# Even and odd mixer layers: attention, convolutions, state-space scan, 512 tokens

A Trainium2 kernel in Tile, and a series of changes to it. Each change is traced through the code, then its result is given.

The kernel runs two layers over 512 tokens of width 1024: an even layer with latent attention and a gated 31-tap convolution, then an odd layer with a bidirectional state-space scan and short convolutions. Projections split each fp32 operand into a high and a low part and accumulate three products per tile in PSUM, with weights prefetched by the `Weights` class. ScalarE does the activations and many PSUM copies, VectorE the fused elementwise work and GpSimd the SBUF-only side work. SBUF pages come from pool tags such as `keep` and `att`, PSUM banks from the four tags in `banks`, and the even pool is closed before the odd pool opens. Tile orders engines and DMAs from the tracked reads and writes and gives each tile its slot at its first write.

## The inputs

The reference program's inputs, by name, type and shape:

~~~text
x: float32 [1, 512, 1024]
norm_e: float32 [1, 1024]
w_in_e: float32 [1, 1024, 4768]
w_uq: float32 [1, 384, 1536]
q_norm: float32 [1, 384]
w_ukv: float32 [1, 256, 2048]
kv_norm: float32 [1, 256]
conv_a_w: float32 [1, 31, 1024]
conv_a_b: float32 [1, 1024]
ln_a_g: float32 [1, 1024]
ln_a_b: float32 [1, 1024]
w_out_e: float32 [1, 2048, 1024]
norm_o: float32 [1, 1024]
w_in_o: float32 [1, 1024, 6192]
conv_c_w: float32 [1, 5, 2560]
conv_c_b: float32 [1, 2560]
dt_bias_f: float32 [1, 24]
dt_bias_b: float32 [1, 24]
a_log_f: float32 [1, 24]
a_log_b: float32 [1, 24]
d_skip: float32 [1, 24]
ssd_norm: float32 [1, 1536]
conv_d_w: float32 [1, 3, 512]
w_out_o: float32 [1, 2048, 1024]
final_norm: float32 [1024]
~~~

## The kernel

This version passes the check below.

~~~python
from contextlib import ExitStack
import concourse.bass as bass
import concourse.tile as tile
from concourse import mybir
F32 = mybir.dt.float32
F32R = mybir.dt.float32r
I32 = mybir.dt.int32
BF16 = mybir.dt.bfloat16
AF = mybir.ActivationFunctionType
ALU = mybir.AluOpType
AX = mybir.AxisListType
PSUM = bass.MemoryType.PSUM
P = 128
S = 512
NT = 4
D = 1024
KT = 8
EPS = 1e-6
HEADS = 16
QK = 96
NOPE = 64
ROPE = 32
HD = 64
GRP = 4
HPG = 6
GW = 384
SH = 24
PC = {}
_o = 0
for _n, _w in (("q_norm", 3), ("kv_norm", 2), ("conv_a_w", 8 * 31), ("conv_a_b", 8),
               ("ln_g", 8), ("ln_b", 8), ("conv_c_w", 20 * 5), ("conv_c_b", 20),
               ("ssd_norm", 12), ("conv_d_w", 4 * 3)):
    PC[_n] = (_o, _w)
    _o += _w
NPC = _o
RC = {}
_o = 0
for _n, _w in (("dt_bias", 48), ("a_log", 48), ("d_skip", 24)):
    RC[_n] = (_o, _w)
    _o += _w
NRC = _o
KC = {}
_o = 0
for _n, _w in (("ident", 128), ("mask_f", 128), ("mask_b", 128), ("cos", 4 * 32), ("sin", 4 * 32)):
    KC[_n] = (_o, _w)
    _o += _w
NKC = _o
def conv_ranges(k):
    r = []
    for j in range(k):
        d = j - k // 2
        if d == 0:
            continue
        lo, hi = max(0, -d), min(S, S - d)
        r.append((j, slice(lo, hi), slice(lo + d, hi + d)))
    return r
EARLY = ("qkv", "a", "g", "uq", "uv", "uk", "zb", "za")
class Weights:
    def __init__(self, tc, pool, slabs, ahead, raw_bufs, bufs):
        self.tc, self.pool, self.slabs = tc, pool, slabs
        self.ahead, self.raw_bufs, self.bufs = ahead, raw_bufs, bufs
        self.ready, self.i = [], 0
    def _prepare(self):
        nc = self.tc.nc
        key, ap, kt, n = self.slabs[self.i]
        eng = nc.vector if key in EARLY or key in ("oe", "oo") and self.i % 2 else nc.gpsimd
        self.i += 1
        raw = self.pool.tile([P, 1152], F32, name="w_raw", tag="w_raw", bufs=self.raw_bufs)[:, :kt * n]
        nc.sync.dma_start(raw, ap)
        hi = self.pool.tile([P, 1152], F32R, name="w_hi", tag="w_hi", bufs=self.bufs)[:, :kt * n]
        lo = self.pool.tile([P, 1152], F32R, name="w_lo", tag="w_lo", bufs=self.bufs)[:, :kt * n]
        nc.scalar.copy(hi, raw)
        eng.tensor_tensor(lo, raw, hi.bitcast(F32), op=ALU.subtract)
        v = lambda t: t.rearrange("p (k n) -> p k n", k=kt)
        self.ready.append((key, v(hi), v(lo)))
    def fetch(self, n):
        while self.i < len(self.slabs) and len(self.ready) < n:
            self._prepare()
    def next(self, key):
        self.fetch(self.ahead + 1)
        k, hi, lo = self.ready.pop(0)
        assert k == key, (k, key)
        return hi, lo
OUT_E = (list(range(8)), [4, 5, 6, 7, 0, 1, 2, 3])
def even_tiles():
    out = ["a", "g", "a", "g", "up0", "uk"]
    for p in range(8):
        out += ["uk"] * (p < 7)
        out += (["a", "g"] if p < 6 else ["za", "za"]) + ["zb"]
        if p % 2 and p < 7:
            out.append("up%d" % ((p + 1) // 2))
    return out + ["za"] * 4
def weight_slabs(A):
    out = []
    def block(key, ap, n, step):
        for k0 in range(0, ap.shape[1], step):
            k1 = min(k0 + step, ap.shape[1])
            out.append((key, ap[:, k0:k1, :].rearrange("p k n -> p (k n)"), k1 - k0, n))
    for b in range(2):
        k0 = 0
        for kt in ((2, 3, 3), (3, 3, 2))[b]:
            out.append(("qkv", A["w_qkv"][b, :, k0:k0 + kt].rearrange("p k n -> p (k n)"), kt, 336))
            k0 += kt
    up = lambda g: (out.append(("uq", A["w_uq"][g], 3, 384)), out.append(("uv", A["w_uv"][g], 2, 256)))
    n = pair = 0
    for key in even_tiles():
        if key[:2] == "up":
            up(int(key[2:]))
        elif key == "uk":
            out.append((key, A["w_uk"][pair], 2, 128))
            pair += 1
        else:
            out.append((key, A["w_cm_e"][n], 8, 128))
            n += 1
    for h in range(2):
        out.extend(("oe", A["w_out_e"][h, i], 2, 512) for i in OUT_E[h])
    n = 0
    for kind, i in ODD_TILES:
        if kind != "z":
            out.append((kind, A["w_cm_o"][n], 8, 128))
            n += 1
        elif i:
            block("z", A["w_z"][i - 1], 384, 3)
        else:
            block("z", A["w_z0"], 432, 2)
    for h in range(2):
        out.extend(("oo", A["w_out_o"][h, i], 2, 512) for i in range(8))
    return out
def odd_tiles():
    group = lambda g: [("C", g), ("B", g), ("x", 3 * g), ("x", 3 * g + 1), ("x", 3 * g + 2)]
    short = lambda i: [("h", i), ("gc", i), ("gb", i), ("zd", i)]
    z = [("z", g) for g in range(4)]
    return z + group(0) + group(1) + short(0) + group(2) + short(1) + group(3) + short(2) + short(3)
ODD_TILES = odd_tiles()
def trunk(ctx, tc, A, out, dbg=None):
    nc = tc.nc
    V, G, SC, T = nc.vector, nc.gpsimd, nc.scalar, nc.tensor
    cp = ctx.enter_context(tc.tile_pool(name="const", bufs=1))
    wp = ctx.enter_context(tc.tile_pool(name="wts", bufs=1))
    wd = ctx.enter_context(tc.tile_pool(name="wide", bufs=1))
    dr = ctx.enter_context(tc.tile_pool(name="dr", bufs=1, space=bass.MemoryType.DRAM))
    bg = ctx.enter_context(tc.tile_pool(name="big", bufs=1))
    layer = ExitStack()
    pg = layer.enter_context(tc.tile_pool(name="even", bufs=1, reuse_waits="tile"))
    ps = ctx.enter_context(tc.tile_pool(name="ps", bufs=1, space=PSUM))
    banks = {"acc": 3, "cv": 1, "sb": 2, "tp": 2}
    npage = {"keep": 16, "att": 21, "keys": 4}
    def page(name, tag, dt=F32):
        return pg.tile([P, S], dt, name=name, tag=tag, bufs=npage[tag])
    def wide(name):
        return wd.tile([P, D], F32, name=name, tag="wide", bufs=4)
    def small(shape, name, bufs=2, dt=F32):
        return cp.tile(shape, dt, name=name, tag=name, bufs=bufs)
    def row(name):
        r = cp.tile([P, D], F32, name="gain", tag="gain", bufs=1)
        nc.sync.dma_start(r, A[name])
        return r
    def bank(tag):
        return ps.tile([P, S], F32, name=tag, tag=tag, bufs=banks[tag])
    def four(which):
        tags = [t for t in banks for _ in range(banks[t])]
        return tags[:4] if which == 0 else tags[4:]
    ne = cp.tile([P, KT], F32, name="ne")
    nc.sync.dma_start(ne, A["ne"])
    warm = cp.tile([P, 1], F32, name="warm")
    V.memset(warm, 0.0)
    SC.activation(warm, warm, AF.Tanh)
    W = Weights(tc, wp, weight_slabs(A), ahead=1, raw_bufs=2, bufs=3)
    kc = cp.tile([P, NKC], F32, name="kc")
    pc = cp.tile([P, NPC], F32, name="pc")
    rc = cp.tile([P, NRC], F32, name="rc")
    def pcs(name, i=None):
        o, w = PC[name]
        return pc[:, o:o + w] if i is None else pc[:, o + i:o + i + 1]
    def kcs(name):
        o, w = KC[name]
        return kc[:, o:o + w]
    ident = kcs("ident")
    def rsqrt(dst, v, n):
        y, t, p, w = (small([P, 8], nm)[:, :n] for nm in ("rs_y", "rs_t", "rs_p", "rs_w"))
        def square_v(o, a):
            if n == 1:
                V.tensor_scalar(o, a, a, v, op0=ALU.mult, op1=ALU.mult)
            else:
                V.tensor_tensor(o, a, a, op=ALU.mult)
                V.tensor_tensor(o, o, v, op=ALU.mult)
        V.tensor_scalar(y.bitcast(I32), v.bitcast(I32), -0.5, float(0x5f3759df), op0=ALU.mult, op1=ALU.add)
        square_v(t, y)
        V.scalar_tensor_tensor(p, t, -10.0 / 3, t, op0=ALU.add, op1=ALU.mult)
        V.scalar_tensor_tensor(w, p, 5.0, y, op0=ALU.add, op1=ALU.mult)
        square_v(t, w)
        V.tensor_scalar(t, t, -27.0 / 1024, 9.0 / 16, op0=ALU.mult, op1=ALU.add)
        V.tensor_tensor(dst, t, w, op=ALU.mult)
    def mean_eps(v, ss, n, eps=EPS):
        V.tensor_scalar(v, ss, 1.0 / n, eps, op0=ALU.mult, op1=ALU.add)
    def split_psum(hi, lo, src, gain=None):
        if gain is None:
            SC.copy(hi, src)
            V.tensor_tensor(lo, src, hi.bitcast(F32), op=ALU.subtract)
        else:
            SC.activation(hi, src, AF.Copy, scale=gain)
            V.scalar_tensor_tensor(lo, src, gain, hi.bitcast(F32), op0=ALU.mult, op1=ALU.subtract)
    def transposed(blocks, tag="tp", rows=P):
        tp = bank(tag)
        for j, b in enumerate(blocks):
            T.transpose(tp[:rows, j * P:(j + 1) * P], b, ident)
        return tp[:rows, :]
    def halves_square(part, x, h):
        j = small([P, S], "junk", bufs=1, dt=BF16)
        SC.activation(j, x[:, h * S:(h + 1) * S], AF.Square, accum_out=part[:, h:h + 1])
        if h == 0:
            mean_eps(part[:, 2:3], part[:, 0:1], D)
        else:
            V.tensor_scalar(part[:, 3:4], part[:, 1:2], 1.0 / D, part[:, 2:3], op0=ALU.mult, op1=ALU.add)
    def rstd(x=None, part=None):
        r = small([P, 1], "rstd", bufs=4)
        if part is None:
            part = small([P, 4], "part", bufs=4)
            for h in range(2):
                halves_square(part, x, h)
        rsqrt(r, part[:, 3:4], 1)
        return r
    def big(name):
        return bg.tile([P, KT, S], F32R, name=name, tag="big", bufs=2)
    def normT(x_tiles, gain, parts, tags):
        hi, lo = big("xT_hi"), big("xT_lo")
        for t in range(NT):
            r, tt = rstd(x_tiles[t], parts[t]), slice(t * P, (t + 1) * P)
            for h in range(2):
                c, hh, kk = page("xn", "keep"), slice(h * S, (h + 1) * S), slice(4 * h, 4 * h + 4)
                V.scalar_tensor_tensor(c, x_tiles[t][:, hh], r, gain[:, hh], op0=ALU.mult, op1=ALU.mult)
                tp = transposed([c[:, k * P:(k + 1) * P] for k in range(4)], tags[t % 2][h])
                split_psum(hi[:, kk, tt], lo[:, kk, tt], tp.rearrange("p (k l) -> p k l", k=4))
        return [hi[:, k] for k in range(KT)], [lo[:, k] for k in range(KT)]
    def mm_cm(key, xT, kk=KT):
        wh, wl = W.next(key)
        a = bank("acc")
        xh, xl = xT
        seq = [p for k in range(kk) for p in ((wh[:, k], xh[k]), (wh[:, k], xl[k]))]
        seq += [(wl[:, k], xh[k]) for k in range(kk)]
        for n, (l, r) in enumerate(seq):
            T.matmul(a, l, r, start=n == 0, stop=n == 3 * kk - 1)
        return a
    def mm_tm(key, xT, nslabs, n, tags, last=1):
        xh, xl = xT
        accs = [bank(t) for t in tags] if nslabs > 1 else [None] * NT
        steps, k0 = [], 0
        for s in range(nslabs):
            w = W.next(key)
            steps.append((k0, *w))
            k0 += w[0].shape[1]
            if nslabs - last <= s < nslabs - 1:
                continue
            for t in range(NT):
                if accs[t] is None:
                    accs[t] = bank(tags[t])
                tt = slice(t * P, (t + 1) * P)
                for i, (k1, wh, wl) in enumerate(steps):
                    kk = range(wh.shape[1])
                    seq = [(x[k1 + k][:, tt], wh[:, k]) for k in kk for x in (xh, xl)]
                    seq += [(xh[k1 + k][:, tt], wl[:, k]) for k in kk]
                    end = s == nslabs - 1 and i == len(steps) - 1
                    for c, (l, r) in enumerate(seq):
                        T.matmul(accs[t][:, :n], l, r, start=k1 == 0 and c == 0, stop=end and c == len(seq) - 1)
                if s == nslabs - 1:
                    yield t, accs[t]
            steps = []
    def gate(dst, z):
        SC.activation(dst, z, AF.Tanh, scale=0.5)
        V.scalar_tensor_tensor(dst, dst, 1.0, z, op0=ALU.add, op1=ALU.mult)
    def split_pages(src, new, pair=None):
        hs, ls = [], []
        for n, o in enumerate(src):
            hi, lo = (b[:, n] for b in pair) if pair and n < KT else (new(), new())
            SC.copy(hi, o)
            (V if n % 3 else G).tensor_tensor(lo, o, hi.bitcast(F32), op=ALU.subtract)
            hs.append(hi)
            ls.append(lo)
        return hs, ls
    xg = [], []
    xt = []
    for k in range(KT):
        if k % 3 == 1:
            W.fetch(1 + k // 3)
        xt.append(page("xt", "att"))
        nc.sync.dma_start(xt[k], A["xT"][k])
        hi, lo = page("xg_hi", "keep", F32R), page("xg_lo", "keep", F32R)
        split_psum(hi, lo, xt[k], ne[:, k:k + 1])
        xg[0].append(hi)
        xg[1].append(lo)
    W.fetch(4)
    x_t = []
    for t in range(NT):
        x_t.append(wide("x_t"))
        nc.sync.dma_start(x_t[t], A["x"][t * P:(t + 1) * P, :])
    for d, n in ((kc, "kc"), (pc, "pc"), (rc, "rc")):
        nc.sync.dma_start(d, A[n])
    ss2, r4 = small([P, NT, 2], "ss2", bufs=1), small([P, NT], "r4", bufs=1)
    for t in range(NT):
        for h in range(2):
            j = small([P, S], "junk", bufs=1, dt=BF16)
            SC.activation(j, x_t[t][:, h * S:(h + 1) * S], AF.Square, accum_out=ss2[:, t, h:h + 1])
    ms = small([P, 4], "ss")
    V.tensor_tensor(ms, ss2[:, :, 0], ss2[:, :, 1], op=ALU.add)
    mean_eps(ms, ms, D)
    rsqrt(r4, ms, NT)
    qkv = [wide("qkv")[:, :672] for _ in range(NT)]
    for b in range(2):
        for t, a in mm_tm("qkv", xg, 3, 336, four(b)):
            SC.activation(qkv[t][:, b * 336:(b + 1) * 336], a[:, :336], AF.Copy, scale=r4[:, t:t + 1])
    rd = dr.tile([NT, P], F32, name="rd")
    nc.sync.dma_start(rd.rearrange("t q -> q t"), r4)
    rb = page("rb", "att")
    nc.sync.dma_start(rb, rd.rearrange("(o t) q -> o (t q)", o=1).broadcast_to([P, S]))
    xT = [], []
    xh, xl = big("xT_hi"), big("xT_lo")
    for k in range(KT):
        V.scalar_tensor_tensor(xt[k], xt[k], ne[:, k:k + 1], rb, op0=ALU.mult, op1=ALU.mult)
        SC.copy(xh[:, k], xt[k])
        (V if k % 2 else G).tensor_tensor(xl[:, k], xt[k], xh[:, k].bitcast(F32), op=ALU.subtract)
        xT[0].append(xh[:, k])
        xT[1].append(xl[:, k])
    cos, sin = (kcs(n).rearrange("p (t d) -> p t d", t=4) for n in ("cos", "sin"))
    def rope(dst, src, shape, c, s, name, G=V):
        tmp = pg.tile(shape, F32, name="rope_" + name, tag="rope_" + name, bufs=2)
        ix = (slice(None),) * (len(shape) - 1)
        a, b = ix + (slice(0, 16),), ix + (slice(16, 32),)
        G.tensor_tensor(tmp[a], src[b], s[a], op=ALU.mult)
        G.tensor_tensor(tmp[b], src[a], s[b], op=ALU.mult)
        G.tensor_tensor(dst, src, c, op=ALU.mult)
        G.tensor_tensor(dst, dst, tmp, op=ALU.add)
    kr = pg.tile([P, NT, 96], F32, name="kr")
    G.memset(kr[:, :, :ROPE], 0.0)
    cT = {}
    for nm, o, w in (("q_norm", 0, 384), ("kv_norm", 384, 256)):
        ss = small([P, 4], "ss")
        rs = small([P, 4], "rs")
        for t in range(NT):
            j = small([P, S], "junk", bufs=1, dt=BF16)
            SC.activation(j[:, :w], qkv[t][:, o:o + w], AF.Square, accum_out=ss[:, t:t + 1])
        mean_eps(ss, ss, w)
        rsqrt(rs, ss, 4)
        for t in range(NT):
            V.tensor_scalar(qkv[t][:, o:o + w], qkv[t][:, o:o + w], rs[:, t:t + 1], None, op0=ALU.mult)
        his, los = [], []
        for k in range(w // P):
            tp = transposed([qkv[t][:, o + k * P:o + (k + 1) * P] for t in range(NT)])
            hi, lo = page("cT_hi", "att", F32R), page("cT_lo", "att", F32R)
            split_psum(hi, lo, tp, pcs(nm, k))
            his.append(hi)
            los.append(lo)
        cT[nm] = (his, los)
    for t in range(NT):
        rope(kr[:, t, ROPE:NOPE], qkv[t][:, 640:672], [P, ROPE], cos[:, t], sin[:, t], "k")
        V.tensor_copy(kr[:, t, NOPE:], kr[:, t, ROPE:NOPE])
    cw = pg.tile([P, 8, 31], F32, name="cw")
    G.tensor_scalar(cw.rearrange("p a b -> p (a b)"), pcs("conv_a_w"), 0.5, 0.0, op0=ALU.mult, op1=ALU.add)
    lg = cp.tile([P, 4, 8], F32, name="lg")
    for i, (nm, f) in enumerate((("ln_g", 0.5), ("ln_b", 0.5), ("ln_g", 0.25), ("ln_b", 0.25))):
        G.tensor_scalar(lg[:, i], pcs(nm), f, 0.0, op0=ALU.mult, op1=ALU.add)
    taps31 = conv_ranges(31)
    def glu():
        pa, pgt = mm_cm("a", xT), mm_cm("g", xT)
        ut = page("u", "keep")
        SC.activation(ut, pgt, AF.Tanh, scale=0.5)
        V.scalar_tensor_tensor(ut, ut, 1.0, pa, op0=ALU.add, op1=ALU.mult)
        return ut
    SIDE = (14, 16, 13, 17, 12, 18, 11, 19)
    def conv31(ct, ut):
        c, w = bank("cv"), pg.tile([P, D], F32, name="side", tag="side", bufs=1)
        side, t = w[:, :S], w[:, S:]
        wt = lambda j: cw[:, ct, j:j + 1]
        SC.activation(c, ut, AF.Identity, scale=wt(15), bias=pcs("conv_a_b", ct))
        taps = {j: (o, i) for j, o, i in taps31}
        for n, j in enumerate(SIDE):
            o, i = taps.pop(j)
            if n == 0:
                G.memset(side[:, 0:1], 0.0)
                G.tensor_scalar(side[:, o], ut[:, i], wt(j), 0.0, op0=ALU.mult, op1=ALU.add)
            else:
                G.tensor_scalar(t[:, o], ut[:, i], wt(j), 0.0, op0=ALU.mult, op1=ALU.add)
                G.tensor_tensor(side[:, o], side[:, o], t[:, o], op=ALU.add)
        for j, (o, i) in taps.items():
            V.scalar_tensor_tensor(c[:, o], ut[:, i], wt(j), c[:, o], op0=ALU.mult, op1=ALU.add)
        cs = pg.tile([P, S], F32, name="cs", tag="cs", bufs=1)
        SC.copy(cs, c)
        G.tensor_tensor(ut, cs, side, op=ALU.add)
    QS = float(QK) ** -0.5
    cb = lambda c: c.rearrange("p t (o i d) -> p t o i d", o=1, i=1).broadcast_to([P, NT, 2, 2, ROPE])
    cosb, sinb = cb(cos), cb(sin)
    keys = [[page("k_t", "keys", F32R) for part in range(2)] for j in range(2)]
    tp = transposed([kr[:, t] for t in range(NT)], "tp", 96)
    for j, r in enumerate((slice(NOPE, 96), slice(0, NOPE))):
        split_psum(*(k[r] for k in keys[j]), tp[r])
    QR, KR = (slice(0, 96), slice(64, 192)), (slice(0, 96), slice(0, 128))
    def up_proj():
        q_tm = pg.tile([P, NT, 2, 192], F32, name="q_tm", tag="m6", bufs=2)
        v_tm = pg.tile([P, NT, 256], F32, name="v_tm", tag="v", bufs=2)
        for t, a in mm_tm("uq", cT["q_norm"], 1, 384, ("acc",) * 4):
            SC.activation(q_tm[:, t].rearrange("p j d -> p (j d)"), a[:, :384], AF.Copy, scale=QS)
            qr = q_tm[:, t, :, NOPE:2 * NOPE].rearrange("p j (i d) -> p j i d", i=2)
            rope(qr, qr, [P, 2, 2, ROPE], cosb[:, t], sinb[:, t], "q")
        for t, a in mm_tm("uv", cT["kv_norm"], 1, 256, ("acc",) * 4):
            SC.copy(v_tm[:, t], a[:, :256])
        return q_tm, v_tm
    def up_keys():
        a = mm_cm("uk", cT["kv_norm"], 2)
        for j, r in enumerate((slice(0, NOPE), slice(NOPE, P))):
            split_psum(*(k[r] for k in keys[j]), a[r])
    def probs(q_tm, n, j, sums):
        r = KR[j]
        tp = transposed([q_tm[:, t, n, QR[j]] for t in range(NT)], "tp", r.stop)
        qh, ql = page("qk_hi", "att", F32R)[r], page("qk_lo", "att", F32R)[r]
        split_psum(qh, ql, tp)
        kh, kl = (k[r] for k in keys[j])
        pr = []
        for q in range(NT):
            s = bank("sb")
            qs = slice(q * P, (q + 1) * P)
            for n, (l, r) in enumerate(((qh, kh), (qh, kl), (ql, kh))):
                T.matmul(s, l[:, qs], r, start=n == 0, stop=n == 2)
            mx = small([P, 1], "mx", bufs=4)
            V.tensor_reduce(mx, s, axis=AX.X, op=ALU.max, negate=True)
            p = page("p", "att")
            SC.activation(p, s, AF.Exp, bias=mx, accum_out=sums[:, q:q + 1])
            pr.append(p)
        return pr
    sd = dr.tile([8, 2, NT, P], F32, name="sums_d")
    def inverse(p, sums):
        V.tensor_scalar(sums, sums, 2.0, None, op0=ALU.mult)
        V.reciprocal(sums, sums)
        nc.sync.dma_start(sd[p].rearrange("h t q -> q h t"), sums)
        inv = page("inv", "att")
        for j in range(2):
            row = sd[p, j].rearrange("(o t) q -> o (t q)", o=1)
            nc.sync.dma_start(inv[j * HD:(j + 1) * HD], row.broadcast_to([HD, S]))
        return inv
    def turn(prs, k):
        pts = []
        for pr in prs:
            tp = transposed([pr[q][:, k * P:(k + 1) * P] for q in range(NT)])
            pt = page("pt", "att")
            (V.tensor_copy if len(pts) else SC.copy)(pt, tp)
            pts.append(pt)
        return pts
    def weigh(prs, allp, v_tm, h0):
        o = bank("acc")
        def mms(k):
            for j, pt in enumerate(allp[k]):
                T.matmul(o[j * HD:(j + 1) * HD], v_tm[:, k, (h0 + j) * HD:(h0 + j + 1) * HD], pt,
                         start=k == 0, stop=k == NT - 1, skip_group_check=True)
        for k in range(NT):
            if k + 2 < NT:
                allp.append(turn(prs, k + 2))
            mms(k)
        return o
    oT = [None] * 16
    u = [glu(), glu()]
    def gate_a(ct):
        z = mm_cm("za", xT)
        oT[8 + ct] = page("oT", "keep")
        gate(oT[8 + ct], z)
    nxt = up_proj()
    up_keys()
    for p in range(8):
        h0 = 2 * (p % 2)
        if h0 == 0:
            q_tm, v_tm = nxt
        sums = small([P, 2, 4], "sums", bufs=2)
        prs = [probs(q_tm, p % 2, j, sums[:, j]) for j in range(2)]
        inv = inverse(p, sums)
        if p < 7:
            up_keys()
        if p < 6:
            u.append(glu())
        else:
            gate_a(2 * p - 12)
            gate_a(2 * p - 11)
        allp = [turn(prs, k) for k in range(2)]
        z = mm_cm("zb", xT)
        if p % 2 == 0:
            pair = wide("oT").rearrange("p (j s) -> p j s", j=2)
        oT[p] = pair[:, p % 2]
        gate(oT[p], z)
        V.tensor_tensor(oT[p], oT[p], inv, op=ALU.mult)
        if p % 2 and p < 7:
            nxt = up_proj()
        o = weigh(prs, allp, v_tm, h0)
        V.tensor_tensor(oT[p], o, oT[p], op=ALU.mult)
    for ct in range(8):
        conv31(ct, u[ct])
    gate_a(4)
    gate_a(5)
    ob = split_pages(oT[:8], lambda: page("o_s", "att", F32R))
    st = [small([P, 2, 6], "bn", bufs=4) for _ in range(NT)]
    for h in range(2):
        for t in range(NT):
            tp = transposed([u[h * 4 + j][:, t * P:(t + 1) * P] for j in range(4)], "tp")
            V.bn_stats(st[t][:, h], tp)
    mv = small([P, NT, 2], "mv", bufs=1)
    rs = small([P, 2, 4], "rs2", bufs=1)
    for t in range(NT):
        V.bn_aggr(mv[:, t], st[t])
    ve = small([P, 4], "ve")
    V.tensor_scalar(ve, mv[:, :, 1], EPS, None, op0=ALU.add)
    rsqrt(rs[:, 0], ve, 4)
    V.tensor_tensor(rs[:, 1], mv[:, :, 0], rs[:, 0], op=ALU.mult)
    ld = dr.tile([2, NT, P], F32, name="ln_d")
    nc.sync.dma_start(ld.rearrange("h t q -> q h t"), rs)
    lb = [page("ln_b", "keys") for _ in range(2)]
    for h in range(2):
        nc.sync.dma_start(lb[h], ld[h].rearrange("(o t) q -> o (t q)", o=1).broadcast_to([P, S]))
    gate_a(6)
    gate_a(7)
    for ct in range(8):
        th, v, y = page("ln_th", "att"), page("ln_v", "att"), u[ct]
        V.tensor_tensor(y, y, lb[0], op=ALU.mult)
        V.tensor_tensor(y, y, lb[1], op=ALU.subtract)
        SC.activation(th, y, AF.Tanh, bias=lg[:, 1, ct:ct + 1], scale=lg[:, 0, ct:ct + 1])
        SC.activation(v, y, AF.Identity, bias=lg[:, 3, ct:ct + 1], scale=lg[:, 2, ct:ct + 1])
        V.scalar_tensor_tensor(v, th, 1.0, v, op0=ALU.add, op1=ALU.mult)
        G.tensor_tensor(oT[8 + ct], oT[8 + ct], v, op=ALU.mult)
    oh, ol = (a + b for a, b in zip(ob, split_pages(oT[8:], None, (big("o_hi"), big("o_lo")))))
    x1 = []
    for t in range(NT):
        x1.append(wide("x1"))
        nc.sync.dma_start(x1[t], A["x"][t * P:(t + 1) * P, :])
    parts = [small([P, 4], "part", bufs=4) for _ in range(NT)]
    for h in range(2):
        c = slice(h * S, (h + 1) * S)
        o = [[p[2 * i + j] for i in OUT_E[h] for j in range(2)] for p in (oh, ol)]
        for t, a in mm_tm("oe", o, 8, 512, four(h), 2 if h else 1):
            V.tensor_tensor(x1[t][:, c], a, x1[t][:, c], op=ALU.add)
            halves_square(parts[t], x1[t], h)
    if dbg == "even":
        for t in range(NT):
            nc.sync.dma_start(out[t * P:(t + 1) * P, :], x1[t])
        layer.close()
        return
    x1d = dr.tile([S, D], F32, name="x1d")
    for t in range(NT):
        nc.sync.dma_start(x1d[t * P:(t + 1) * P, :], x1[t])
    xT = normT(x1, row("norm_o"), parts, (("cv", "acc"), ("acc", "acc")))
    layer.close()
    pg = ctx.enter_context(tc.tile_pool(name="odd", bufs=1, reuse_waits="tile"))
    npage = {"keep": 4}
    def bc(col, n, w):
        return col.rearrange("p (n o) -> p n o", o=1).broadcast_to([P, n, w])
    def over_t(row, n):
        return row.rearrange("p (o n) -> p o n", o=1).broadcast_to([P, NT, n])
    NH = 2 * SH
    def one(shape, name, dt=F32):
        return pg.tile(shape, dt, name=name)
    def tmp(name, tag, bufs, shape=(P, S), dt=F32):
        return pg.tile(list(shape), dt, name=name, tag=tag, bufs=bufs)
    def prow(nm):
        return rc[:, RC[nm][0]:RC[nm][0] + RC[nm][1]]
    zg = [tmp("zg", "zg", GRP, (P, NT, GW)) for _ in range(GRP)]
    dtr = one([P, NT, NH], "dtr")
    taps5, taps3 = conv_ranges(5), conv_ranges(3)
    def conv5(key, i, c):
        z = mm_cm(key, xT)
        w = lambda j: pc[:, PC["conv_c_w"][0] + i * 5 + j:PC["conv_c_w"][0] + i * 5 + j + 1]
        d = tmp("c5t", "c5", 3)
        SC.activation(c, z, AF.Identity, scale=w(2), bias=pcs("conv_c_b", i))
        for j, o, ii in taps5:
            V.scalar_tensor_tensor(c[:, o], z[:, ii], w(j), c[:, o], op0=ALU.mult, op1=ALU.add)
        SC.activation(d, c, AF.Tanh, scale=0.5)
        V.scalar_tensor_tensor(c, d, 1.0, c, op0=ALU.add, op1=ALU.mult)
    oF = [None] * 16
    c4 = lambda t: t.rearrange("p (c l) -> p c l", c=NT)
    inp = [dict() for _ in range(GRP)]
    sc = {}
    def channel_tile(kind, i):
        if kind == "z":
            n = GW if i else GW + NH
            for t, a in mm_tm("z", xT, 3 if i else 4, n, four(1 - i % 2)):
                if not i:
                    V.tensor_tensor(dtr[:, t], a[:, GW:GW + NH], prow("dt_bias"), op=ALU.add)
                gate(zg[i][:, t], a[:, :GW])
        elif kind == "C":
            inp[i]["C"] = tmp("CT", "CT", 2)
            conv5("C", 16 + i, inp[i]["C"])
            inp[i]["x"] = tmp("xs", "xs", 2, (P, NT, GW))
        elif kind == "B":
            bt = tmp("BT", "BT", 1)
            conv5("B", 12 + i, bt)
            tp = transposed([bt[:, t * P:(t + 1) * P] for t in range(NT)], "sb")
            inp[i]["B"], inp[i]["Bt"] = bt, tmp("Bt", "Bt", 1)
            SC.copy(inp[i]["Bt"], tp)
        elif kind == "x":
            c = tmp("c5", "c5", 3)
            conv5("x", i, c)
            tp = transposed([c[:, t * P:(t + 1) * P] for t in range(NT)], "sb")
            g, j = divmod(i, 3)
            SC.copy(inp[g]["x"][:, :, j * P:(j + 1) * P], c4(tp))
        elif kind == "h":
            sc["h"] = tmp("sc_h", "c5", 3)
            SC.copy(sc["h"], mm_cm("h", xT))
        elif kind == "gc":
            z, hp = mm_cm("gc", xT), sc["h"]
            V.tensor_tensor(hp, z, hp, op=ALU.mult)
            c = oF[i] = page("oF", "keep")
            SC.activation(c, hp, AF.Copy, scale=cdw[:, i, 1:2])
            for j, o, ii in taps3:
                V.scalar_tensor_tensor(c[:, o], hp[:, ii], cdw[:, i, j:j + 1], c[:, o], op0=ALU.mult, op1=ALU.add)
        elif kind == "gb":
            z = mm_cm("gb", xT)
            V.tensor_tensor(oF[i], z, oF[i], op=ALU.mult)
        else:
            z = mm_cm("zd", xT)
            gate(sc["h"], z)
            G.tensor_tensor(oF[i], oF[i], sc["h"], op=ALU.mult)
    todo = iter(ODD_TILES)
    def fill(n):
        for _ in range(n):
            kind_i = next(todo, None)
            if kind_i:
                channel_tile(*kind_i)
    fill(2)
    d1, d2, d3, dt = (one([P, NT, NH], n) for n in ("d1", "d2", "d3", "dt"))
    V.scalar_tensor_tensor(d1, dtr, -1.0, dtr, op0=ALU.mult, op1=ALU.min)
    SC.activation(d1, d1, AF.Exp)
    V.tensor_scalar(d2, d1, 2.0, None, op0=ALU.add)
    V.reciprocal(d2, d2)
    V.tensor_tensor(d1, d1, d2, op=ALU.mult)
    V.tensor_tensor(d2, d1, d1, op=ALU.mult)
    V.tensor_scalar(d3, d2, 1.0 / 17, None, op0=ALU.mult)
    for k in (15, 13, 11, 9, 7, 5, 3):
        V.scalar_tensor_tensor(d3, d3, 1.0 / k, d2, op0=ALU.add, op1=ALU.mult)
    V.scalar_tensor_tensor(d3, d3, 1.0, d1, op0=ALU.add, op1=ALU.mult)
    V.tensor_scalar(dtr, dtr, 0.0, None, op0=ALU.max)
    V.scalar_tensor_tensor(dt, d3, 2.0, dtr, op0=ALU.mult, op1=ALU.add)
    aexp = one([P, NH], "aexp")
    SC.activation(aexp, prow("a_log"), AF.Exp)
    V.scalar_tensor_tensor(d1, dt, -1.0, over_t(aexp, NH), op0=ALU.mult, op1=ALU.mult)
    nacs = one([P, NT, NH], "nacs")
    acs = dr.tile([2, SH, S], F32, name="acs")
    back = bank("tp")
    for d in range(2):
        tp = transposed([d1[:, t, d * SH:(d + 1) * SH] for t in range(NT)], "tp", SH)
        cs = tmp("cs", "c5", 3)[:SH]
        for c in range(NT):
            o, i, z = cs[:, c * P:(c + 1) * P], tp[:, c * P:(c + 1) * P], ident[:SH]
            if d:
                o, i = o[:, ::-1], i[:, ::-1]
            V.tensor_tensor_scan(o, i, z, 0.0, op0=ALU.add, op1=ALU.bypass)
        nc.sync.dma_start(acs[d], cs)
        for c in range(NT):
            T.transpose(back[:, c * NH + d * SH:c * NH + (d + 1) * SH], cs[:, c * P:(c + 1) * P], ident[:SH, :SH])
    V.tensor_scalar(nacs, back[:, :NT * NH].rearrange("p (t h) -> p t h", t=NT), -1.0, None, op0=ALU.mult)
    tot = bank("tp")[:, :NT * NH].rearrange("p (t h) -> p t h", t=NT)
    for d, l in ((0, P - 1), (1, 0)):
        T.matmul(tot[:, :, d * SH:(d + 1) * SH], ident[:, l:l + 1].broadcast_to([P, P]),
                 nacs[:, :, d * SH:(d + 1) * SH], start=d == 0, stop=d == 1, skip_group_check=True)
    dec, ea, eA = d2, d3, dtr
    SC.activation(eA, tot, AF.Exp, scale=-1.0)
    V.tensor_tensor(dec, tot, nacs, op=ALU.subtract)
    V.tensor_scalar(dec, dec, -1.0, 0.0, op0=ALU.mult, op1=ALU.min)
    SC.activation(dec, dec, AF.Exp)
    SC.activation(ea, nacs, AF.Exp, scale=-1.0)
    V.tensor_scalar(ea, ea, 0.25, None, op0=ALU.mult)
    V.tensor_scalar(dt, dt, 0.5, None, op0=ALU.mult)
    V.tensor_tensor(dec, dec, dt, op=ALU.mult)
    nacsb = nacs.rearrange("p t (d h) -> p d t h", d=2)
    dsk = one([P, SH], "dsk")
    V.tensor_scalar(dsk, prow("d_skip"), 0.5, None, op0=ALU.mult)
    cdw = one([P, 4, 3], "cdw")
    V.tensor_scalar(cdw.rearrange("p a b -> p (a b)"), pcs("conv_d_w"), 0.5, None, op0=ALU.mult)
    def gw(name, bufs):
        return tmp(name, name, bufs, (P, GW))
    h3 = lambda t: t.rearrange("p (h d) -> p h d", d=HD)
    masks = [kcs(n).rearrange("p (o l) -> p o l", o=1).broadcast_to([P, NT, P]) for n in ("mask_f", "mask_b")]
    def heads(g):
        return [slice(d * SH + g * HPG, d * SH + (g + 1) * HPG) for d in range(2)]
    def ssd_prepare(g):
        CT, BT, Bt, xs = (inp[g][k] for k in ("C", "B", "Bt", "x"))
        hs = heads(g)
        cb = bank("tp")
        for c in range(NT):
            cc = slice(c * P, (c + 1) * P)
            T.matmul(cb[:, cc], BT[:, cc], CT[:, cc], start=c == 0, stop=c == 3, skip_group_check=True)
        cbm = [tmp("cbm", "cbm", 4) for _ in range(2)]
        for d in range(2):
            V.tensor_tensor(c4(cbm[d]), c4(cb), masks[d], op=ALU.mult)
        St = [[None] * NT for _ in range(2)]
        for d in range(2):
            seq = list(range(NT)) if d == 0 else list(range(NT - 1, -1, -1))
            prev = None
            for n, c in enumerate(seq[:-1]):
                w = gw("gt", 4)
                V.tensor_tensor(h3(w), h3(xs[:, c]), bc(dec[:, c, hs[d]], HPG, HD), op=ALU.mult)
                sp = bank("tp")
                T.matmul(sp[:, :GW], Bt[:, c * P:(c + 1) * P], w, start=True, stop=True)
                st = gw("St", 12)
                if prev is None:
                    SC.copy(st, sp[:, :GW])
                else:
                    G.tensor_tensor(h3(st), h3(prev), bc(eA[:, c, hs[d]], HPG, HD), op=ALU.mult)
                    V.tensor_tensor(st, sp[:, :GW], st, op=ALU.add)
                prev = St[d][seq[n + 1]] = st
        return cbm, St
    ahead = []
    def decays(n):
        while len(ahead) <= min(n, SH - 1):
            e = wide("e").rearrange("p (d s) -> p d s", d=2)
            src = acs[:, len(ahead)].rearrange("d (o s) -> o d s", o=1)
            nc.sync.dma_start(e, src.broadcast_to([P, 2, S]))
            ahead.append(e)
    def ssd_pairs(g, cbm, St, fills):
        CT, xs = inp[g]["C"], inp[g]["x"]
        hs = heads(g)
        for j in range(3):
            pr = slice(j * P, (j + 1) * P)
            yd = bank("cv")
            for i in range(2):
                hh = g * HPG + 2 * j + i
                hf, hb = hh, SH + hh
                decays(hh + 2)
                rb, f = ahead[hh], tmp("f", "f", 3, (P, 2, S))
                for d, hd in ((0, hf), (1, hb)):
                    for c in range(NT):
                        cc = slice(c * P, (c + 1) * P)
                        SC.activation(f[:, d, cc], cbm[d][:, cc], AF.Copy, scale=dt[:, c, hd:hd + 1])
                rb4 = rb.rearrange("p d (c l) -> p d c l", c=NT)
                V.tensor_tensor(rb4, rb4, nacsb[:, :, :, hh:hh + 1].broadcast_to([P, 2, NT, P]), op=ALU.add)
                e = rb[:, 0]
                V.tensor_tensor(e, rb[:, 0], rb[:, 1], op=ALU.min)
                SC.activation(e, e, AF.Exp)
                V.tensor_tensor(f[:, 0], f[:, 0], f[:, 1], op=ALU.add)
                f = f[:, 0]
                V.tensor_tensor(f, e, f, op=ALU.mult)
                for c in range(NT):
                    o = c * P + i * HD
                    T.matmul(yd[:, o:o + HD], f[:, c * P:(c + 1) * P],
                             xs[:, c, (2 * j + i) * HD:(2 * j + i + 1) * HD],
                             start=(i == 0 and c == 0), stop=(i == 1 and c == NT - 1), skip_group_check=True)
            yt = xs[:, :, pr]
            yd4 = yd.rearrange("p (c h d) -> p c h d", c=NT, h=2)
            y4 = yt.rearrange("p c (h d) -> p c h d", h=2)
            for i in range(2):
                hh = g * HPG + 2 * j + i
                V.scalar_tensor_tensor(y4[:, :, i], y4[:, :, i], dsk[:, hh:hh + 1], yd4[:, :, i],
                                       op0=ALU.mult, op1=ALU.add)
            for d in range(2):
                c0 = 1 - d
                yo = bank("tp")
                for n in range(3):
                    c = c0 + n
                    T.matmul(yo[:, n * P:(n + 1) * P], CT[:, c * P:(c + 1) * P], St[d][c][:, pr],
                             start=n == 0, stop=n == 2, skip_group_check=True)
                yw = gw("gt", 4)
                e2 = ea[:, c0:c0 + 3, hs[d].start + 2 * j:hs[d].start + 2 * j + 2]
                q4 = lambda a: a[:, :GW].rearrange("p (c h d) -> p c h d", c=3, h=2)
                V.tensor_tensor(q4(yw), q4(yo), e2.rearrange("p c (h o) -> p c h o", o=1).broadcast_to([P, 3, 2, HD]),
                                op=ALU.mult)
                yc = yt[:, c0:c0 + 3]
                V.tensor_tensor(yc, yc, yw.rearrange("p (c d) -> p c d", c=3), op=ALU.add)
            zj = zg[g][:, :, pr]
            G.tensor_tensor(yt, yt, zj, op=ALU.mult)
            fill(fills[j])
    def ssd_finish(g):
        xs = inp[g]["x"]
        rs = small([P, 4], "rs")
        ss = small([P, 4], "ss")
        for c in range(NT):
            j = small([P, S], "junk", bufs=1, dt=BF16)
            SC.activation(j[:, :GW], xs[:, c], AF.Square, accum_out=ss[:, c:c + 1])
        mean_eps(ss, ss, GW, 4 * EPS)
        rsqrt(rs, ss, 4)
        for c in range(NT):
            V.tensor_scalar(xs[:, c], xs[:, c], rs[:, c:c + 1], None, op0=ALU.mult)
        for j in range(3):
            i = 3 * g + j
            tp = transposed([xs[:, c, j * P:(j + 1) * P] for c in range(NT)])
            if g < GRP - 1:
                oF[4 + i] = zg[g].rearrange("p c d -> p (c d)")[:, j * S:(j + 1) * S]
                SC.activation(oF[4 + i], tp, AF.Copy, scale=pcs("ssd_norm", i))
            else:
                hi, lo = tmp("o_hi", *(("c5", 3), ("c5", 3), ("CT", 2))[j], dt=F32R), \
                    tmp("o_lo", *(("c5", 3), ("BT", 1), ("CT", 2))[j], dt=F32R)
                split_psum(hi, lo, tp, pcs("ssd_norm", i))
                last.append((hi, lo))
    last = []
    fill(7)
    pre = ssd_prepare(0)
    for g in range(GRP):
        ssd_pairs(g, *pre, ((2, 2, 1), (3, 3, 3), (3, 3, 3), (3, 3, 2))[g])
        if g < GRP - 1:
            pre = ssd_prepare(g + 1)
        ssd_finish(g)
    free = []
    def more():
        if not free:
            free.extend(page("o_s", "keep", F32R) for _ in range(4))
            for _ in range(2):
                z = tmp("o_s", "zg", GRP, (P, NT * GW), F32R)
                free.extend(z[:, k * S:(k + 1) * S] for k in range(3))
        return free.pop(0)
    oh, ol = split_pages(oF[:13], more, (big("o_hi"), big("o_lo")))
    oh, ol = oh + [h for h, _ in last], ol + [l for _, l in last]
    x1 = []
    for t in range(NT):
        x1.append(wide("x1"))
        nc.sync.dma_start(x1[t], x1d[t * P:(t + 1) * P, :])
    fg = row("norm_f")
    parts = [small([P, 4], "part", bufs=4) for _ in range(NT)]
    for h in range(2):
        c = slice(h * S, (h + 1) * S)
        for t, a in mm_tm("oo", (oh, ol), 8, 512, four(h), 3 if h else 1):
            V.tensor_tensor(x1[t][:, c], a, x1[t][:, c], op=ALU.add)
            halves_square(parts[t], x1[t], h)
            if h:
                r = rstd(part=parts[t])
                for i in range(2):
                    o = slice(i * S, (i + 1) * S)
                    if i and t < NT - 1:
                        SC.activation(x1[t][:, o], x1[t][:, o], AF.Copy, scale=r)
                        G.tensor_tensor(x1[t][:, o], x1[t][:, o], fg[:, o], op=ALU.mult)
                    else:
                        V.scalar_tensor_tensor(x1[t][:, o], x1[t][:, o], r, fg[:, o], op0=ALU.mult, op1=ALU.mult)
                    nc.sync.dma_start(out[t * P:(t + 1) * P, o], x1[t][:, o])
def _layouts(inp):
    import numpy as np
    f = lambda n: np.asarray(inp[n])
    c = np.ascontiguousarray
    A = {}
    A["x"] = c(f("x")[0])
    cols = lambda v: v.reshape(-1, P).T
    dw = lambda w: w.T.reshape(-1, P, w.shape[0]).transpose(1, 0, 2).reshape(P, -1)
    pc = {"q_norm": cols(f("q_norm")[0]), "kv_norm": cols(f("kv_norm")[0]),
          "conv_a_w": dw(f("conv_a_w")[0]), "conv_a_b": cols(f("conv_a_b")[0]), "ln_g": cols(f("ln_a_g")[0]),
          "ln_b": cols(f("ln_a_b")[0]), "conv_c_w": dw(f("conv_c_w")[0]),
          "conv_c_b": cols(f("conv_c_b")[0]), "ssd_norm": cols(f("ssd_norm")[0]), "conv_d_w": dw(f("conv_d_w")[0])}
    A["pc"] = c(np.concatenate([pc[n] for n in PC], axis=1))
    row = np.concatenate([f("dt_bias_f")[0], f("dt_bias_b")[0], f("a_log_f")[0], f("a_log_b")[0], f("d_skip")[0]])
    A["rc"] = c(np.broadcast_to(row, (P, NRC)))
    A["xT"] = c(f("x")[0].T.reshape(KT, P, S))
    A["ne"] = c(cols(f("norm_e")[0]))
    for n, v in (("norm_o", f("norm_o")[0]), ("norm_f", f("final_norm"))):
        A[n] = c(np.broadcast_to(v, (P, D)))
    i = np.arange(P)
    half = ROPE // 2
    inv = np.float32(10000.0) ** (-np.arange(half, dtype=np.float32) / np.float32(half))
    ang = (np.arange(S, dtype=np.float32)[:, None] * inv[None, :]).astype(np.float32)
    cs, sn = np.cos(ang), np.sin(ang)
    tok = lambda a: a.reshape(NT, P, ROPE).transpose(1, 0, 2).reshape(P, -1)
    kc = {"ident": np.eye(P), "mask_f": 0.25 * (i[:, None] <= i[None, :]), "mask_b": 0.25 * (i[:, None] >= i[None, :]),
          "cos": tok(np.concatenate([cs, cs], 1)), "sin": tok(np.concatenate([-sn, sn], 1))}
    A["kc"] = c(np.concatenate([kc[n] for n in KC], axis=1).astype(np.float32))
    kp = lambda w: w.reshape(-1, P, w.shape[1])
    cm = lambda w: w.reshape(KT, P, -1, P).transpose(2, 1, 0, 3)
    w = f("w_in_e")[0]
    A["w_qkv"] = c(kp(w[:, :672]).reshape(KT, P, 2, 336).transpose(2, 1, 0, 3))
    t = cm(w[:, 672:])
    first = {"zb": 0, "a": 8, "g": 16, "za": 24}
    order = []
    for k in even_tiles():
        if k in first:
            order.append(first[k])
            first[k] += 1
    A["w_cm_e"] = c(t[order].reshape(32, P, 1024))
    w_uq = f("w_uq")[0].reshape(-1, 8, 2, QK)
    w_uq = np.concatenate([w_uq[:, :, 0], w_uq[:, :, 1, NOPE:], w_uq[:, :, 1, :NOPE]], axis=2).reshape(-1, HEADS * QK)
    A["w_uq"] = c(kp(w_uq).reshape(3, P, 4, 384).transpose(2, 1, 0, 3).reshape(4, P, 1152))
    w = f("w_ukv")[0].reshape(2, P, HEADS, 2, 64)
    A["w_uk"] = c(w[:, :, :, 0].reshape(2, P, 8, 128).transpose(2, 1, 0, 3).reshape(8, P, 256))
    A["w_uv"] = c(w[:, :, :, 1].reshape(2, P, 4, 256).transpose(2, 1, 0, 3).reshape(4, P, 512))
    wo = lambda w, order: c(kp(w)[order].reshape(8, 2, P, 2, 512).transpose(3, 0, 2, 1, 4).reshape(2, 8, P, 1024))
    A["w_out_e"] = wo(f("w_out_e")[0], list(range(16)))
    w = f("w_in_o")[0]
    tm = lambda w: c(kp(w).transpose(1, 0, 2))
    A["w_z0"] = tm(np.concatenate([w[:, :384], w[:, 4096:4144]], axis=1))
    A["w_z"] = c(kp(w[:, 384:1536]).reshape(KT, P, 3, 384).transpose(2, 1, 0, 3))
    t = cm(np.concatenate([w[:, 1536:4096], w[:, 4144:]], axis=1))
    first = {"x": 0, "B": 12, "C": 16, "gb": 20, "gc": 24, "h": 28, "zd": 32}
    order = [first[k] + i for k, i in ODD_TILES if k != "z"]
    A["w_cm_o"] = c(t[order].reshape(36, P, 1024))
    A["w_out_o"] = wo(f("w_out_o")[0], list(range(12, 16)) + list(range(12)))
    return A
def _program(arrays, dbg=None):
    import concourse.bacc as bacc
    nc = bacc.Bacc("TRN2", target_bir_lowering=False, num_devices=1)
    A = {n: nc.dram_tensor("in_" + n, a.shape, mybir.dt.from_np(a.dtype), kind="ExternalInput").ap()
         for n, a in arrays.items()}
    out = nc.dram_tensor("out", (S, D), F32, kind="ExternalOutput").ap()
    with tile.TileContext(nc) as tc, ExitStack() as ctx:
        trunk(ctx, tc, A, out, dbg)
    return nc
def kernel(**inputs):
    from concourse.bass_utils import run_bass_kernel_spmd
    arrays = _layouts(inputs)
    nc = _program(arrays)
    r = run_bass_kernel_spmd(nc, [{"in_" + n: a for n, a in arrays.items()}], core_ids=[0])
    return r.results[0]["out"].reshape(1, S, D)
~~~

## The check

Each version is built for the chip and then run in the instruction-level simulator with its race detector on. The run must end, and the outputs must be finite and agree with the reference within bounds. A version can fail by a data race (a PSUM bank conflict among them), a semaphore race, a deadlock, NaN or inf, wrong values, a read of memory that it has not written, or a refusal by the build. The simulator fills memory that was never written with NaN and refuses most reads of bytes that still belong to an earlier tile. Tile gives a tile its slot at its first write; tiles of one tag take their slots in the order in which the code first writes them, while other ready work may be reordered; a deadlock over slots is found when the kernel is built.

## Change 1, to the kernel above

~~~diff
--- before.py
+++ after.py
@@ -680,9 +680,9 @@
         for c in range(NT):
             cc = slice(c * P, (c + 1) * P)
             T.matmul(cb[:, cc], BT[:, cc], CT[:, cc], start=c == 0, stop=c == 3, skip_group_check=True)
-        cbm = [tmp("cbm", "cbm", 4) for _ in range(2)]
+        cbm = tmp("cbm", "cbm", 2, (P, 2, S))
         for d in range(2):
-            V.tensor_tensor(c4(cbm[d]), c4(cb), masks[d], op=ALU.mult)
+            V.tensor_tensor(c4(cbm[:, d]), c4(cb), masks[d], op=ALU.mult)
         St = [[None] * NT for _ in range(2)]
         for d in range(2):
             seq = list(range(NT)) if d == 0 else list(range(NT - 1, -1, -1))
~~~

The two `cbm` tiles of each group become one `(P, 2, S)` tile under the same tag with two buffers, and `ssd_prepare` writes its halves as `cbm[:, d]`. Two things are to be checked: whether two buffers of tag `cbm` cover the groups whose masks are live together, and whether each read of `cbm` in `ssd_pairs` selects all 128 partitions of direction `d`.

The line `pre = ssd_prepare(g + 1)` stands after `ssd_pairs(g, *pre, ...)`, so every read of group g's masks is traced before group g + 1's masks are first written. Group g + 2 is the first to need group g's slot, and its reads are then long traced. One merged tile takes 2 × 512 × 4 bytes, 4 KiB per partition, and two of them take 8 KiB, as four 2 KiB tiles did. Two buffers cover the live groups.

`ssd_prepare` writes `cbm[:, d]`, which is 128 partitions of half d, and returns the tile itself. The reader in `ssd_pairs` is `cbm[d][:, cc]`. On a list, `[d]` picks a tile. On a tile of shape `(P, 2, S)`, `[d]` picks partition d and leaves (2, 512), which `[:, cc]` cuts to (2, 128).

The Trainium skill's SBUF page says that an operand's partitions come from dim 0 alone. The input therefore names 2 partitions while the output `f[:, d, cc]` names 128. The first such activation, at g = 0, j = 0, i = 0, d = 0, c = 0, cannot be built.

Verdict: the build refuses it.

Result: the version was refused by the build.

~~~text
AssertionError: activation partition size mismatch: AP[0] has 128 partitions, AP[1] has 2 partitions
  line 893, in kernel: nc = _program(arrays)
  line 888, in _program: trunk(ctx, tc, A, out, dbg)
  line 788, in trunk: ssd_pairs(g, *pre, ((2, 2, 1), (3, 3, 3), (3, 3, 3), (3, 3, 2))[g])
  line 724, in ssd_pairs: SC.activation(f[:, d, cc], cbm[d][:, cc], AF.Copy, scale=dt[:, c, hd:hd + 1])
~~~

## Change 2, to the kernel above

~~~diff
--- before.py
+++ after.py
@@ -152,7 +152,7 @@
     def small(shape, name, bufs=2, dt=F32):
         return cp.tile(shape, dt, name=name, tag=name, bufs=bufs)
     def row(name):
-        r = cp.tile([P, D], F32, name="gain", tag="gain", bufs=1)
+        r = pg.tile([P, D], F32, name="gain")
         nc.sync.dma_start(r, A[name])
         return r
     def bank(tag):
@@ -228,7 +228,7 @@
             r, tt = rstd(x_tiles[t], parts[t]), slice(t * P, (t + 1) * P)
             for h in range(2):
                 c, hh, kk = page("xn", "keep"), slice(h * S, (h + 1) * S), slice(4 * h, 4 * h + 4)
-                V.scalar_tensor_tensor(c, x_tiles[t][:, hh], r, gain[:, hh], op0=ALU.mult, op1=ALU.mult)
+                V.scalar_tensor_tensor(c, x_tiles[t][:, hh], r, gain[h], op0=ALU.mult, op1=ALU.mult)
                 tp = transposed([c[:, k * P:(k + 1) * P] for k in range(4)], tags[t % 2][h])
                 split_psum(hi[:, kk, tt], lo[:, kk, tt], tp.rearrange("p (k l) -> p k l", k=4))
         return [hi[:, k] for k in range(KT)], [lo[:, k] for k in range(KT)]
~~~

The `gain` row moves from the constant pool to the pool that `pg` names, and `normT` takes its gain operand as `gain[h]` in place of `gain[:, hh]`. Two things are to be checked: whether `gain[h]` names 128 partitions by the 512 columns of half `h`, and whether the pool bound to `pg` at each call of `row` has room for `gain`.

`r = pg.tile([P, D], F32, name="gain")` has dim 0 = 128 partitions and dim 1 = 1024 columns. The index `gain[h]` has one entry, so it falls on dim 0: `gain[0]` is what partition 0 holds, a single dimension of 1024. The half's column slice `hh` no longer appears in this operand. In the same instruction `c` and `x_tiles[t][:, hh]` are 128 partitions by 512 columns. An operand's dim 0 is its partitions, so the gain operand names 1024 partitions against 128. The first instruction of this form, at t = 0, h = 0 under `normT(x1, row("norm_o"), ...)`, is rejected as it is traced.

For the room, `gain` is 1024 × 4 bytes, 4 KiB per partition. `row("norm_o")` is called before `layer.close()`, with `pg` bound to the even pool, and `row("norm_f")` after `pg` is rebound to the odd pool. Those pools are never open together, and the constant pool gives up the same 4 KiB, so the sum in each phase is unchanged. Room is not what decides; the partition count is.

Verdict: the build refuses it.

Result: the version was refused by the build.

~~~text
AssertionError: scalar_tensor_tensor partition size mismatch: AP[0] has 128 partitions, AP[2] has 1024 partitions
  line 893, in kernel: nc = _program(arrays)
  line 888, in _program: trunk(ctx, tc, A, out, dbg)
  line 543, in trunk: xT = normT(x1, row("norm_o"), parts, (("cv", "acc"), ("acc", "acc")))
  line 231, in normT: V.scalar_tensor_tensor(c, x_tiles[t][:, hh], r, gain[h], op0=ALU.mult, op1=ALU.mult)
~~~

## Change 3, to the kernel above

~~~diff
--- before.py
+++ after.py
@@ -717,18 +717,19 @@
                 hh = g * HPG + 2 * j + i
                 hf, hb = hh, SH + hh
                 decays(hh + 2)
-                rb, f = ahead[hh], tmp("f", "f", 3, (P, 2, S))
-                for d, hd in ((0, hf), (1, hb)):
-                    for c in range(NT):
-                        cc = slice(c * P, (c + 1) * P)
-                        SC.activation(f[:, d, cc], cbm[d][:, cc], AF.Copy, scale=dt[:, c, hd:hd + 1])
-                rb4 = rb.rearrange("p d (c l) -> p d c l", c=NT)
-                V.tensor_tensor(rb4, rb4, nacsb[:, :, :, hh:hh + 1].broadcast_to([P, 2, NT, P]), op=ALU.add)
-                e = rb[:, 0]
-                V.tensor_tensor(e, rb[:, 0], rb[:, 1], op=ALU.min)
+                rb = ahead[hh]
+                e, f = rb[:, 0], tmp("f", "f", 3)
+                for c in range(NT):
+                    cc = slice(c * P, (c + 1) * P)
+                    SC.activation(f[:, cc], cbm[0][:, cc], AF.Copy, scale=dt[:, c, hf:hf + 1])
+                    V.scalar_tensor_tensor(f[:, cc], cbm[1][:, cc], dt[:, c, hb:hb + 1], f[:, cc],
+                                           op0=ALU.mult, op1=ALU.add)
+                for c in range(NT):
+                    cc = slice(c * P, (c + 1) * P)
+                    SC.activation(e[:, cc], rb[:, 0, cc], AF.Identity, bias=nacs[:, c, hf:hf + 1])
+                    V.scalar_tensor_tensor(e[:, cc], rb[:, 1, cc], nacs[:, c, hb:hb + 1], e[:, cc],
+                                           op0=ALU.add, op1=ALU.min)
                 SC.activation(e, e, AF.Exp)
-                V.tensor_tensor(f[:, 0], f[:, 0], f[:, 1], op=ALU.add)
-                f = f[:, 0]
                 V.tensor_tensor(f, e, f, op=ALU.mult)
                 for c in range(NT):
                     o = c * P + i * HD
~~~

The `ssd_pairs` step now builds `f` and `e` chunk by chunk, pairing a ScalarE activation with a fused VectorE operation, and `f` shrinks to one page. Two things are to be checked: whether each chunk of `rb[:, 0]` is read before `e`, which shares its bytes, overwrites it, and whether the `dt` and `nacs` columns at `hf` and `hb` match the direction of their `cbm` and `rb` operands.

`e = rb[:, 0]` shares bytes with direction 0 only. For each c, `SC.activation(e[:, cc], rb[:, 0, cc], AF.Identity, ...)` reads those 128 columns and writes the same columns, element on element, and no later line needs their old values. The fused VectorE line then reads `rb[:, 1, cc]`, which is the other half, and the new `e[:, cc]`. Tile orders that read behind the ScalarE write, and the Exp over all of `e` behind the four VectorE writes. Each chunk is read before it is overwritten.

`decays` loads `acs[:, hh]`, so `rb[:, d]` is direction d of head hh. `nacs` keeps direction d at columns d × 24 + hh, which is `hf = hh` for 0 and `hb = SH + hh` for 1. The lines pair `cbm[0]` and `rb[:, 0]` with `hf`, and `cbm[1]` and `rb[:, 1]` with `hb`, so the directions match.

The four chunks of 128 write all 512 columns of `f` before the multiply reads it. `op1=ALU.min` comes ahead of the Exp, so the direction with the non-positive exponent is kept and the Exp is at most 1.

Verdict: it passes the check.

Result: the version passed the check.

## Change 4, to the kernel above

~~~diff
--- before.py
+++ after.py
@@ -662,7 +662,9 @@
     V.tensor_scalar(ea, ea, 0.25, None, op0=ALU.mult)
     V.tensor_scalar(dt, dt, 0.5, None, op0=ALU.mult)
     V.tensor_tensor(dec, dec, dt, op=ALU.mult)
-    nacsb = nacs.rearrange("p t (d h) -> p d t h", d=2)
+    V.tensor_scalar(d1, dt, 1e-37, None, op0=ALU.max)
+    SC.activation(d1, d1, AF.Ln)
+    V.tensor_tensor(nacs, nacs, d1, op=ALU.add)
     dsk = one([P, SH], "dsk")
     V.tensor_scalar(dsk, prow("d_skip"), 0.5, None, op0=ALU.mult)
     cdw = one([P, 4, 3], "cdw")
@@ -680,9 +682,9 @@
         for c in range(NT):
             cc = slice(c * P, (c + 1) * P)
             T.matmul(cb[:, cc], BT[:, cc], CT[:, cc], start=c == 0, stop=c == 3, skip_group_check=True)
-        cbm = [tmp("cbm", "cbm", 4) for _ in range(2)]
+        cbm = tmp("cbm", "cbm", 2, (P, 2, S))
         for d in range(2):
-            V.tensor_tensor(c4(cbm[d]), c4(cb), masks[d], op=ALU.mult)
+            V.tensor_tensor(c4(cbm[:, d]), c4(cb), masks[d], op=ALU.mult)
         St = [[None] * NT for _ in range(2)]
         for d in range(2):
             seq = list(range(NT)) if d == 0 else list(range(NT - 1, -1, -1))
@@ -717,19 +719,13 @@
                 hh = g * HPG + 2 * j + i
                 hf, hb = hh, SH + hh
                 decays(hh + 2)
-                rb, f = ahead[hh], tmp("f", "f", 3, (P, 2, S))
+                rb, f = ahead[hh], tmp("f", "f", 3)
                 for d, hd in ((0, hf), (1, hb)):
                     for c in range(NT):
                         cc = slice(c * P, (c + 1) * P)
-                        SC.activation(f[:, d, cc], cbm[d][:, cc], AF.Copy, scale=dt[:, c, hd:hd + 1])
-                rb4 = rb.rearrange("p d (c l) -> p d c l", c=NT)
-                V.tensor_tensor(rb4, rb4, nacsb[:, :, :, hh:hh + 1].broadcast_to([P, 2, NT, P]), op=ALU.add)
-                e = rb[:, 0]
-                V.tensor_tensor(e, rb[:, 0], rb[:, 1], op=ALU.min)
-                SC.activation(e, e, AF.Exp)
-                V.tensor_tensor(f[:, 0], f[:, 0], f[:, 1], op=ALU.add)
-                f = f[:, 0]
-                V.tensor_tensor(f, e, f, op=ALU.mult)
+                        SC.activation(rb[:, d, cc], rb[:, d, cc], AF.Exp, bias=nacs[:, c, hd:hd + 1])
+                V.scalar_tensor_tensor(rb, rb, 1e38, cbm, op0=ALU.min, op1=ALU.mult)
+                V.tensor_tensor(f, rb[:, 0], rb[:, 1], op=ALU.add)
                 for c in range(NT):
                     o = c * P + i * HD
                     T.matmul(yd[:, o:o + HD], f[:, c * P:(c + 1) * P],
~~~

The log of `dt` is added into `nacs`, each direction of `rb` is exponentiated separately, clamped and multiplied by a merged `cbm` tile, and the halves are summed into `f`. Two things are to be checked: whether every use of `nacs` and `d1` that needs the old values precedes their overwriting, and whether the clamped exponential times `cbm` is zero wherever the mask is zero.

The matmuls into `tot`, the subtraction into `dec` and `SC.activation(ea, nacs, AF.Exp, scale=-1.0)` read `nacs`, and the transposes behind `acs` read `d1`. All stand above the new lines, and Tile keeps an overwrite behind earlier reads. The old values are used in time.

Take d = 1, c = 0. The scan runs over `o[:, ::-1]`, so column l of `rb[:, 1, cc]` is the sum of −dt·exp(a_log) over tokens l to 127, and the bias on partition i is that sum from i, negated, plus the log of the halved `dt`. For l > i the exponent is that log plus l − i positive steps. `mask_b` is zero on just these 8128 of 16384 places. There `op0=ALU.min` with 1e38, then the zero of `cbm`, give zero.

The clamp comes after the Exp, however. fp32 overflows above 88.7, while up to 127 steps add up with no bound ahead of `AF.Exp`. In the masked half of `rb[:, 1, cc]`, each exponent past that bound is written as inf, which the check forbids. The clamp and mask that follow would turn it to 0.

Verdict: it produces NaN or inf.

Result: the version produced NaN or inf.

~~~text
NonfiniteError: dt.float32@e_5573_set+512:[[1024, 128], [1, 128]]_acted has 7869 nonfinite elements, 48.028564453125%
~~~

## Change 5, to the kernel above

~~~diff
--- before.py
+++ after.py
@@ -680,9 +680,9 @@
         for c in range(NT):
             cc = slice(c * P, (c + 1) * P)
             T.matmul(cb[:, cc], BT[:, cc], CT[:, cc], start=c == 0, stop=c == 3, skip_group_check=True)
-        cbm = [tmp("cbm", "cbm", 4) for _ in range(2)]
+        cbm = tmp("cbm", "cbm", 2, (P, 2, S))
         for d in range(2):
-            V.tensor_tensor(c4(cbm[d]), c4(cb), masks[d], op=ALU.mult)
+            V.tensor_tensor(c4(cbm[:, d]), c4(cb), masks[d], op=ALU.mult)
         St = [[None] * NT for _ in range(2)]
         for d in range(2):
             seq = list(range(NT)) if d == 0 else list(range(NT - 1, -1, -1))
@@ -717,19 +717,13 @@
                 hh = g * HPG + 2 * j + i
                 hf, hb = hh, SH + hh
                 decays(hh + 2)
-                rb, f = ahead[hh], tmp("f", "f", 3, (P, 2, S))
+                rb, f = ahead[hh], tmp("f", "f", 3)
                 for d, hd in ((0, hf), (1, hb)):
                     for c in range(NT):
                         cc = slice(c * P, (c + 1) * P)
-                        SC.activation(f[:, d, cc], cbm[d][:, cc], AF.Copy, scale=dt[:, c, hd:hd + 1])
-                rb4 = rb.rearrange("p d (c l) -> p d c l", c=NT)
-                V.tensor_tensor(rb4, rb4, nacsb[:, :, :, hh:hh + 1].broadcast_to([P, 2, NT, P]), op=ALU.add)
-                e = rb[:, 0]
-                V.tensor_tensor(e, rb[:, 0], rb[:, 1], op=ALU.min)
-                SC.activation(e, e, AF.Exp)
-                V.tensor_tensor(f[:, 0], f[:, 0], f[:, 1], op=ALU.add)
-                f = f[:, 0]
-                V.tensor_tensor(f, e, f, op=ALU.mult)
+                        SC.activation(rb[:, d, cc], rb[:, d, cc], AF.Exp, bias=nacs[:, c, hd:hd + 1])
+                V.scalar_tensor_tensor(rb, rb, 1e38, cbm, op0=ALU.min, op1=ALU.mult)
+                V.tensor_tensor(f, rb[:, 0], rb[:, 1], op=ALU.add)
                 for c in range(NT):
                     o = c * P + i * HD
                     T.matmul(yd[:, o:o + HD], f[:, c * P:(c + 1) * P],
~~~

The two `cbm` tiles merge into one, and `ssd_pairs` exponentiates each direction of `rb` with its `nacs` bias, clamps it, multiplies by `cbm` and sums the halves into `f`. Two things are to be checked: whether the clamped product is finite and zero wherever the mask in `cbm` is zero, and whether each direction's term in `f` carries its factor `dt`.

Take d = 1, c = 0. `acs[1]` is scanned over `o[:, ::-1]`, so column l of `rb[:, 1, cc]` is the sum of −dt·exp(a_log) over tokens l to 127, and `nacs` on partition i is the negated sum from i. For l > i the exponent is the sum of l − i positive steps, and `mask_b` is zero there, at 8128 of 16384 places. `op0=ALU.min` with 1e38 followed by the zero in `cbm` gives a finite zero. The Exp runs before that clamp. fp32 overflows above 88.7, up to 127 steps add up, and no line ahead of `AF.Exp` bounds them, since the `ALU.min` of the two directions is gone. In the masked half of `rb[:, 1, cc]`, each exponent past that bound is written as inf.

The removed activation carried `scale=dt[:, c, hd:hd + 1]`. The new `f` is the sum of exponentials times `cbm`, and `cbm` is `cb` times the mask, so `dt` is missing: a second fault. It shows only when outputs are compared, and the Exp writes its inf before that.

The clamp and mask that follow would turn the inf to 0, while the missing `dt` would still spoil the result.

Verdict: it produces NaN or inf.

Result: the version produced NaN or inf.

~~~text
NonfiniteError: dt.float32@e_5570_set+512:[[1024, 128], [1, 128]]_acted has 7879 nonfinite elements, 48.089599609375%
~~~
